# A change to a kernel

A Trainium2 kernel in raw Bass. Each change is traced through the code before it is run; then its result is given, and at the end why.

## The inputs

From the reference program:

~~~python
D_MODEL = 1024
BATCH = 1
SEQ = 1024
DEPTH = 2
N_META = 16
HEAD_DIM = 128
HA = 4
HB = 4
DA = HA * HEAD_DIM
DB = HB * HEAD_DIM
CONV_WIDTH = 4
CHUNK = 64
Q_BLOCK = 128
W_IN_COLS = 4 * DA + 2 * HA + 3 * DB
SSM_WIDTH = D_MODEL
GROUP = 16
N_GROUPS = SSM_WIDTH // GROUP
STATE = 64
D_FF = int(math.ceil(8 * D_MODEL / 3 / 256)) * 256
N_EVEN = (DEPTH + 1) // 2
N_ODD = DEPTH // 2
EPS = 1e-6
kernel_name = "hybrid_deltanet_stickbreak_s5_trunk"
~~~

The reference program's inputs, by name, type and shape:

~~~text
x: float32 [1, 1024, 1024]
meta_tokens: float32 [16, 1024]
norm_mix_pre: float32 [2, 1024]
norm_mix_post: float32 [2, 1024]
norm_ffn_pre: float32 [2, 1024]
norm_ffn_post: float32 [2, 1024]
ffn_w_gate: float32 [2, 1024, 2816]
ffn_w_up: float32 [2, 1024, 2816]
ffn_w_down: float32 [2, 2816, 1024]
hyb_w_in: float32 [1, 1024, 3592]
hyb_conv_w: float32 [1, 4, 1536]
dn_a_log: float32 [1, 4]
dn_dt_bias: float32 [1, 4]
dn_out_norm: float32 [1, 128]
hyb_w_out: float32 [1, 1024, 1024]
ssm_w_in: float32 [1, 1024, 1024]
ssm_lambda_re: float32 [1, 64, 64]
ssm_lambda_im: float32 [1, 64, 64]
ssm_log_step: float32 [1, 64]
ssm_b_re: float32 [1, 64, 64, 16]
ssm_b_im: float32 [1, 64, 64, 16]
ssm_c_re: float32 [1, 64, 16, 64]
ssm_c_im: float32 [1, 64, 16, 64]
ssm_d: float32 [1, 1024]
ssm_w_glu: float32 [1, 1024, 2048]
~~~

## The kernel

This version passes the check below. Parts that the changes do not touch are left out, as marked.

~~~python
from contextlib import ExitStack
import numpy as np
import concourse.bass as bass
from concourse import mybir
F32 = mybir.dt.float32
F32R = mybir.dt.float32r
I32 = mybir.dt.int32
ALU = mybir.AluOpType
ACT = mybir.ActivationFunctionType
P = 128
N_META, SEQ, D = 16, 1024, 1024
T = N_META + SEQ
KT = D // P
HEADS = 4
# ... lines 15 to 21 left out
BLOCKS = (T + P - 1) // P
# ... lines 23 to 41 left out
STREAM = [
# ... lines 43 to 45 left out
    ("w_out_b", 1, [2, 3, 4, 5, 0, 1]),
# ... lines 47 to 60 left out
HB = P // 2
# ... lines 62 to 76 left out
GROUPS_BEFORE = {"gates": 0, "in_proj": 3, "w_out_a": 87, "w_out_b": 93, "ssm_in": 111, "glu_a": 135, "glu_b": 147}
# ... lines 78 to 84 left out
def turn_group(g):
    hd, i = divmod(g, BLOCKS)
    return 3 + hd * (3 + sum(HEAD_GROUPS)) + sum(HEAD_GROUPS[0:i]) + (3 if i > V_AT and hd < HEADS - 1 else 0)
# ... lines 88 to 127 left out
def dn_views(carve):
    v = {"rows": carve(0, T_ROWS), "cols": carve(T_ROWS, BLOCKS, HEADS), "state": carve(1188, 512)}
    for s in range(2):
# ... lines 131 to 135 left out
        pair = lambda i, half: carve(at + 512 * i + 256 * half, HEADS, HB)
        v[s]["x"], v[s]["xt"] = pair(9, 0), pair(9, 1)
        v[s]["m"] = [pair(11, half) for half in range(2)]
        v[s]["p"] = pair(12, 0)
        v[s]["kd"], v[s]["kd_off"] = pair(14, 0), pair(14, 1)
# ... lines 141 to 253 left out
def trunk(nc, xT, wstream, small_in, const_in, s5_in, outT):
    with ExitStack() as ctx:
# ... lines 256 to 294 left out
        psum = ctx.enter_context(nc.psum_tensor("psum", [P, 8, 512], F32))
        bank = [psum[:, i, :] for i in range(8)]
# ... lines 297 to 302 left out
        def over_heads(m):
            return m.rearrange("p (a c) -> p a c", a=1).to_broadcast([P, HEADS, HB])
        half_rows = [slice(0, HB), slice(HB, P)]
        def blocks2(b):
            return b[:, 0:HEADS * HB].rearrange("p (h c) -> p h c", h=HEADS)
        def h4(v):
            return v.rearrange("p (h c) -> p h c", h=HEADS)
# ... lines 310 to 316 left out
        group_done = sem("group_done")
        group_free = sem("group_free")
# ... lines 319 to 325 left out
        nm_high = sem("nm_high")
# ... lines 327 to 333 left out
        glu_mul = sem("glu_mul")
# ... lines 335 to 343 left out
        sk = {k: sem("sb_" + k) for k in (
            "loaded0", "loaded1", "stay_masked", "beta_masked", "z", "stay", "beta", "w", "w_t", "wt_sb", "o", "o_hi", "o_lo")}
# ... lines 346 to 384 left out
        def acc_complete(r, c, half):
            if r == 1:
                return group_free, 6 + GROUPS_BEFORE["w_out_b"] + 6 * (c + 1)
            if r == 3:
                return glu_mul, 3 + 15 + 3 * (c + 1)
# ... lines 390 to 399 left out
        def last_reader(name, i, slot):
# ... lines 401 to 405 left out
            if name == "ssm_in":
                return group_done, GROUPS_BEFORE[name] + (3 * slot + 15 if i else 8 + slot + 1)
            if name == "w_out_b" or (name == "glu_b" and i == 1):
                return group_done, GROUPS_BEFORE[name] + i * 18 + 12 + slot + 1
            at = GROUPS_BEFORE[name] + i * 12
# ... lines 411 to 415 left out
        def _(sp):
# ... lines 417 to 423 left out
            def load_out_weights(m, s):
                sp.dma_start(z["b"][s], s5_set[m][:, N_SET_A:N_SET_ALL]).then_inc(s5[f"b_loaded{s}"], 16)
            def load_u(m):
                if m >= U_BUFS:
                    sp.wait_ge(s5["y"], m - U_BUFS + 1)
                if m < 4:
                    sp.wait_ge(u_stored[m], 16 * 2)
                else:
                    sp.wait_ge(u_moved[m % 2], 16 * (m // 2 - 1))
                sp.dma_start(s5_u_in[m % U_BUFS].rearrange("p g j -> p (g j)"),
                             s5_u[m].rearrange("t (c g) j -> (t c) (g j)", g=GPT)).then_inc(s5[f"u_loaded{m % U_BUFS}"], 16)
            def load_y(m):
                sp.wait_ge(s5["y_stored"], 16 * (m + 2))
                sp.wait_ge(s5["gelu"], m + 1)
                sp.dma_start(z["yh"].rearrange("p (r j) -> p r j", r=CH),
                             s5_y[m].rearrange("(r c) (g j) -> (c g) r j", r=CH, g=GPT)
                             ).then_inc(s5["y_loaded"], 16)
            def copy_toeplitz(m):
                sp.wait_ge(s5["k_stored"], (m + 2) * (16 * CH))
                for t in range(CH):
                    sp.dma_start(s5_set[m][t * G_CH:t * G_CH + G_CH, A_TOEPLITZ:N_SET_ALL].rearrange("c (g w) -> c g w", g=GPT),
                                 s5_k[:, m, :, t * G_CH:t * G_CH + P]).then_inc(s5["t_stored"], 16)
            def s5_first_loads(m):
                load_phases(m)
                load_out_weights(m, m)
                load_u(m)
            def s5_tile(m):
                s = m % 2
                if m + 4 < KT:
                    sp.wait_ge(s5["v"], m + 1)
                    load_win(m + 4)
                if m + 2 < KT:
                    sp.wait_ge(s5["x"], m + 1)
                    load_phases(m + 2)
                if m:
# ... lines 459 to 467 stand in the diff
                a, n = CUTS[c]
                sp.dma_start(first_h[c][:, :, 0:n], xT[:, :, a:a + n]).then_inc(first_loaded[c], 16)
            for at, end in ((C_INCL, C_LEVEL), (C_SEL, N_CONST_USED)):
                sp.dma_start(const[:, at:end], const_in[:, at:end]).then_inc(zeros_written, 16)
            masks = lambda x: x.rearrange("p (l c) -> p l c", c=P)
            for half, r in enumerate(half_rows):
                cols = slice(HB * half, HB * half + HB)
                at, end = C_LEVEL, C_LEVEL + P * (LEVELS - 1)
                sp.dma_start(masks(const[r, at:end])[:, :, 0:HB], masks(const_in[r, at:end])[:, :, cols]
                             ).then_inc(zeros_written, 16)
                sp.dma_start(const[r, end:end + HB], const_in[r, C_ID:C_ID + P][:, cols]).then_inc(zeros_written, 16)
            def by_channel(name, slab):
                return slab.rearrange("(g c) w -> c g w", g=GPT) if name[0:3] == "glu" else slab
            for name, count, slots in STREAM:
                base = first_slab(name)
                def load(i, name=name, slots=slots, base=base, js=range(SLOTS)):
                    for j, slot in list(enumerate(slots))[js.start:js.stop]:
                        n = base + i * len(slots) + j
                        sp.wait_ge(split_done, n + 1)
                        sp.dma_start(stage[:, slot % 2, :], by_channel(name, wstream[n])
                                     ).then_inc(stage_loaded[slot % 2], 16)
                if name == "ssm_in":
                    load(0)
                    sp.wait_ge(s5["set_stored"], 16 * KT + 16)
                    sp.wait_ge(x_ready, 14)
                    load_win(0)
                    load_win(1)
                    load(1, js=range(0, 2))
                    sp.sem_inc(s5["gelu"], 1)
                    sp.wait_ge(x_ready, 18)
                    sp.wait_ge(s5["t_stored"], 16 * CH * KT)
# ... lines 499 to 528 left out
        def _(pool):
# ... lines 530 to 540 left out
                        pool.wait_ge(*last_reader(before, i - 1, slot))
                    elif slot in last_of:
                        pool.wait_ge(*last_reader(*last_of[slot], slot))
                    if name == "glu_a" and j == 3:
                        pool.wait_ge(s5["x"], KT)
                    if name == "in_proj" and before is None and j in (1, 2):
                        pool.wait_ge(x_ready, 4 if j == 1 else 6)
                    per_block = lambda w: w.rearrange("p (k c) -> p k c", c=P)
                    if name == "ssm_in":
                        per_block = lambda w: w.rearrange("p (k c g) -> p k c g", c=G_CH, g=GPT)
                        src = stage[:, h, :].rearrange("p (k g c) -> p k c g", c=G_CH, g=GPT)
                        ones_block = ones.rearrange("p (a c g) -> p a c g", a=1, c=G_CH).to_broadcast([P, KT, G_CH, GPT])
                    else:
                        src, ones_block = per_block(stage[:, h, :]), all_ones
                    pool.tensor_tensor(per_block(w_hi[:, slot, :]), src, ones_block, ALU.mult).then_inc(high_split, 1)
                    pool.wait_ge(high_split, n + 1)
                    pool.tensor_tensor(per_block(w_lo[:, slot, :]), src, per_block(w_hi[:, slot, :]).bitcast(F32),
                                       ALU.subtract).then_inc(split_done, 1)
            all_ones = ones.rearrange("p (a c) -> p a c", a=1).to_broadcast([P, KT, P])
            pool.wait_ge(params_loaded, 32)
            def mask_diagonals():
                sv = sb_views(carve)
                for g in range(HEADS * BLOCKS):
                    q0, nq, nk = query_block(g % BLOCKS)
                    stay, beta = sv["stay"][g % 2][0:nq, q0:nk], sv["beta"][g % 3][0:nq, q0:nk]
                    pool.wait_ge(sk["stay"], g + 1)
                    pool.affine_select(stay, stay, [[-1, nq]], ALU.is_gt, 1.0, base=0, channel_multiplier=1
                                       ).then_inc(sk["stay_masked"], 1)
                    pool.wait_ge(sk["beta"], g + 1)
                    pool.affine_select(beta, beta, [[-1, nq]], ALU.is_gt, 0.0, base=0, channel_multiplier=1
                                       ).then_inc(sk["beta_masked"], 1)
# ... lines 572 to 577 stand in the diff
                elif count > 2:
                    with pool.Fori(1, count) as i:
                        split(name, slots, i, name)
                for slot in slots:
                    last_of[slot] = (name, count - 1)
        @block.tensor
        def _(pe):
            mm = pe.matmul
            def gemm(out, slot, k, xk, cut, first, last, hi=x_hi, lo=x_lo):
                a, n = cut
                wk = slice(k * P, k * P + P)
                mm(out[:, 0:n], w_hi[:, slot, wk], hi[:, xk, a:a + n], start=first, stop=False)
                mm(out[:, 0:n], w_hi[:, slot, wk], lo[:, xk, a:a + n], start=False, stop=False)
                return mm(out[:, 0:n], w_lo[:, slot, wk], hi[:, xk, a:a + n], start=False, stop=last)
            def tile_groups(name, i, group0, js=None):
                _, slots = slots_of(name)
                for j, slot in list(enumerate(slots))[js or slice(None)]:
                    pe.wait_ge(split_done, split_value(name, i, j))
                    for c, cut in enumerate(CUTS):
                        g = group0 + (i * len(slots) + j) * len(CUTS) + c
                        pe.wait_ge(group_free, g + 1)
                        for k in range(KT):
                            last = gemm(bank[(j * len(CUTS) + c) % 6], slot, k, k, cut, k == 0, k == KT - 1)
                        last.then_inc(group_done, 1)
            def halved_gemm(out, slot, cut, piece):
                a, n = cut
                for k in range(KT):
                    if k % 4 == 0:
                        pe.wait_ge(nm_high, 2 * piece + k // 4 + 1)
                    wk = slice(k * P, k * P + P)
                    mm(out[:, 0:n], w_hi[:, slot, wk], x_hi[:, k, a:a + n], start=k == 0, stop=False)
# ... lines 609 to 618 left out
            def cut_groups(name, i, group0, c, places):
                _, slots = slots_of(name)
                for p in places:
                    j = out_tile(c, p)
                    pe.wait_ge(split_done, split_value(name, i, j))
                    pe.wait_ge(group_free, group0 + len(slots) * c + p + 1)
# ... lines 625 to 627 left out
            def glu_groups(name, i, item, pair, c, parts=(0, 1)):
                _, slots = slots_of(name)
                for v in parts:
                    pe.wait_ge(split_done, split_value(name, i, 2 * pair + v))
                    if v == 0:
                        pe.wait_ge(glu_mul, item + 1)
                    for k in range(KT):
                        last = gemm(glu_bank(item, v), slots[2 * pair + v], k, k, LATE_CUTS[c], k == 0, k == KT - 1)
                    last.then_inc(group_done, 1)
            def norm_sum(r, c, m):
                n = cuts_of(r)[c][1]
                e = norm_event(r, c, m)
                sums, sq = sums_of(r, c), first_sq[c] if r == 0 else sq_halves
                if r == 0:
                    if c == 2:
                        pe.wait_ge(nm_normed, 2)
                elif r == 4 and c == 2:
                    pe.wait_ge(act_f32, 12 * PAIRS + 1)
                elif r == 4 and c:
                    pe.wait_ge(nm_resid, 2 * (3 * (r - 1) + c))
                elif r and not m:
                    pe.wait_ge(nm_normed, 2 * (3 * r + c))
                elif r:
                    pe.wait_ge(nm_resid, 2 * (3 * (r - 1) + c + 1))
                planes = KT // 2 if folded(r) else KT
                if folded(r):
                    pe.wait_ge(nm_folded, fold_event(r, c, m) + 1)
                for k in range(planes):
                    if k % 4 == 0 and not folded(r):
                        pe.wait_ge(nm_square, 2 * e + k // 4 + 1)
                    last = mm(sums[:, 0:n], ones, sq[k // 4][:, k % 4, 0:n], start=(k == 0), stop=(k == planes - 1))
                last.then_inc(nm_sum, 1)
# ... lines 660 to 672 left out
                    last = mm(o, zb["m"][1][:, q, :], zb["cc"][1][:, q, :, :], start=False, stop=True)
                last.then_inc(s5["k"], 1)
            def ffn(layer, r):
                name = f"ffn{layer}"
                base = layer * PAIRS
                def hidden(i, c, f, piece=None, between=None):
                    pe.wait_ge(split_done, split_value(name, i, 2 * f + 1))
                    step = (base + i) * 6 + 2 * c + f
                    pe.wait_ge(act_f32, step + 1)
                    for s in (2 * f, 2 * f + 1):
                        if s % 2 and between is not None:
                            norm_sum(*between)
                        if s == 0 and piece is not None:
                            last = halved_gemm(bank[s], s, cuts_of(r)[c], piece)
                            continue
                        for k in range(KT):
                            last = gemm(bank[s], s, k, k, cuts_of(r)[c], k == 0, k == KT - 1)
                    last.then_inc(gu_done, 1)
                def down(i, c):
                    pe.wait_ge(act_ready, (base + i) * 6 + 2 * c + 2)
                    for m in range(KT):
                        if m % 4 == 0:
                            pe.wait_ge(split_done, split_value(name, i, 4 + m // 4))
                        pe.wait_ge(down_free, (base + i) * 24 + c * 8 + m + 1)
                        b = bank[4 + (8 * c + m) % DOWN_BANKS]
                        slot = 4 + m // 4
                        for kk in range(2):
                            last = gemm(b, slot, kk * 4 + m % 4, kk, cuts_of(r)[c], kk == 0, kk == 1, act_hi, act_lo)
                        last.then_inc(down_done, 1)
                def pair(i):
                    for c in range(3):
# ... lines 704 to 714 stand in the diff
                down(0, 1)
                down(0, 2)
                with pe.Fori(1, end - 1) as i:
                    for c in range(3):
                        hidden(i, c, 0)
                        if layer == 0 and c == 1:
                            build_turn(i - 1, 0)
                        hidden(i, c, 1)
                        if layer == 0 and c == 1:
                            build_turn(i - 1, 1)
                    if layer == 0:
                        build_k(i - 1)
                    for c in range(3):
                        down(i, c)
                pair(end - 1)
                down(end - 1, 0)
                down(end - 1, 1)
                hidden(end, 0, 0)
                hidden(end, 0, 1)
                down(end - 1, 2)
                hidden(end, 1, 0)
                down(end, 0)
                hidden(end, 1, 1)
                norm_sum(r + 1, 0, 0)
                hidden(end, 2, 0)
                down(end, 1)
                if r + 1 < 4:
                    norm_sum(r + 1, 0, 1)
                hidden(end, 2, 1)
                norm_sum(r + 1, 1, 0)
                down(end, 2)
                if r + 1 == 4:
                    norm_sum(4, 2, 0)
            pe.wait_ge(params_loaded, 32)
            for c in range(3):
                norm_sum(0, c, 1)
            pe.wait_ge(group_free, 6)
# ... lines 752 to 766 left out
            def in_proj_steps(first, count):
                for at in range(first, first + count):
# ... lines 769 to 772 left out
                    if k == 0:
                        if c == 0:
                            pe.wait_ge(split_done, split_value("in_proj", i, j))
                        pe.wait_ge(group_free, g + 1 if tile == 0 else 6 + g)
# ... lines 777 to 782 left out
            b_p, b_up, b_t, b_s0, b_s1, b_x, b_y, b_z = (
                bank[0], up_bank[:, 0:HEADS * HB], up_bank[:, HEADS * HB:2 * HEADS * HB], *bank[3:8])
            def heads(f):
                for h in range(HEADS):
# ... lines 787 to 827 left out
            def dn_level_p(n, lev):
# ... lines 829 to 836 left out
                if lev == LEVELS - 1:
                    pe.wait_ge(dn["kd"], n + 1)
                    low, high = half_rows
                    for h in range(HEADS):
                        last = mm(o[high, h, :], w["kd_off"][low, h, :], w["x"][low, h, :], start=True, stop=True)
                else:
                    pe.wait_ge(dn["masked"], masked_event(n, lev) + 1)
                    for h in range(HEADS):
# ... lines 845 to 847 left out
            def dn_level_up(n, lev):
# ... lines 849 to 858 left out
                if lev == LEVELS - 1:
                    low, high = half_rows
                    for h in range(HEADS):
                        last = mm(o[low, h, :], w["p"][high, h, :], h4(w["u"])[high, h, HB:P], start=True, stop=True)
                if lev < end and lev < LEVELS - 2:
                    for h in range(HEADS):
                        for r in half_rows:
                            last = mm(o[r, h, :], w["xt"][r, h, :], w["p"][r, h, :], start=True, stop=True)
                if lev == LEVELS - 2:
                    low = half_rows[0]
                    for h in range(HEADS):
                        mm(o[low, h, :], w["xt"][low, h, :], w["p"][low, h, :], start=True, stop=True)
                if lev == min(end, LEVELS - 2):
                    for h in range(HEADS):
# ... lines 873 to 959 left out
            def sb_values(hd):
                pe.wait_ge(sk[f"loaded{hd % 2}"], 48 * (hd // 2 + 1))
                for n, j0 in enumerate(range(0, BLOCKS, 4)):
                    g = value_group(hd) + n
                    if g > 1:
                        pe.wait_ge(sk["wt_sb"], g - 1)
# ... lines 966 to 969 left out
                    last.then_inc(sk["w_t"], 1)
            def sb_scores(g):
                hd, i = divmod(g, BLOCKS)
                q0, nq, nk = query_block(i)
                if i == 0:
                    pe.wait_ge(sk[f"loaded{hd % 2}"], 48 * (hd // 2 + 1))
                if g > 1:
                    pe.wait_ge(sk["beta"], g if i in (0, BLOCKS - 1) else g - 1)
# ... lines 978 to 982 left out
                last.then_inc(sk["z"], 1)
            def sb_turn(g):
                _, nq, nk = query_block(g % BLOCKS)
                pe.wait_ge(sk["w"], g + 1)
                for n, j0 in enumerate(range(0, g % BLOCKS + 1, 4)):
                    t = turn_group(g) + n
                    pe.wait_ge(sk["wt_sb"], t - 1)
                    for j in range(j0, min(j0 + 4, g % BLOCKS + 1)):
                        w = min(P, nk - j * P)
                        last = pe.transpose(bank[4 + t % 2][0:w, j % 4 * P:j % 4 * P + nq],
                                            sv["beta"][g % 3][0:nq, j * P:j * P + w], ident[0:nq, 0:nq])
                    last.then_inc(sk["w_t"], 1)
            def sb_out(g):
                hd, i = divmod(g, BLOCKS)
                _, nq, nk = query_block(i)
                pe.wait_ge(sk["wt_sb"], turn_group(g) + HEAD_GROUPS[i])
                if g > 1:
                    pe.wait_ge(sk["o_lo"], g - 1)
                for j in range(i + 1):
                    w = min(P, nk - j * P)
                    last = mm(bank[6 + g % 2][:, 0:nq], sv["vt"][hd % 2][0:w, j * P:j * P + P],
                              sv["wt"][g % 2][0:w, j, 0:nq], start=(j == 0), stop=(j == i))
                last.then_inc(sk["o"], 1)
            pe.wait_ge(group_free, 6 + GATE_GROUPS + len(CUTS) * N_PROJ)
            sb_values(0)
            sb_scores(0)
            sb_scores(1)
            for g in range(HEADS * BLOCKS):
                sb_turn(g)
                if g + 2 < HEADS * BLOCKS:
                    sb_scores(g + 2)
                sb_out(g)
                if g % BLOCKS == V_AT and g // BLOCKS < HEADS - 1:
                    sb_values(g // BLOCKS + 1)
            pe.wait_ge(dn["out"], 2)
            pe.wait_ge(sk["o_lo"], HEADS * BLOCKS)
            tile_groups("w_out_a", 0, GROUPS_BEFORE["w_out_a"])
            g0 = GROUPS_BEFORE["w_out_b"]
            cut_groups("w_out_b", 0, g0, 0, range(6))
            for c in (1, 2):
# ... lines 1023 to 1029 stand in the diff
                    pe.wait_ge(split_done, split_value("ssm_in", i, j))
                    g = GROUPS_BEFORE["ssm_in"] + 12 * i + 4 * c + j
                    pe.wait_ge(group_free, g + 1)
                    if (i, j) == (0, 0):
                        halved_gemm(bank[4 * c % 6], 0, CUTS[c], 6 + c).then_inc(group_done, 1)
                        continue
                    for k in range(KT):
                        last = gemm(bank[(4 * c + j) % 6], j, k, k, CUTS[c], k == 0, k == KT - 1)
                    last.then_inc(group_done, 1)
            def ssm_late(hs):
                for h in hs:
                    j, c = divmod(h, 3)
                    if c == 0:
                        pe.wait_ge(split_done, split_value("ssm_in", 1, j))
                    if h > 1:
                        pe.wait_ge(group_free, 6 + GROUPS_BEFORE["ssm_in"] + 12 + h - 1)
                    for k in range(KT):
                        last = gemm(bank[6 + h % 2], j, k, k, CUTS[c], k == 0, k == KT - 1)
                    last.then_inc(group_done, 1)
            ssm_piece(0, 0, (0, 1))
            norm_sum(2, 1, 1)
            ssm_piece(0, 0, (2,))
            norm_sum(2, 2, 0)
            ssm_piece(0, 0, (3,))
            ssm_piece(0, 1, (0,))
            norm_sum(2, 2, 1)
            ssm_piece(0, 1, (1, 2, 3))
            ssm_piece(0, 2)
            z = s5_views(carve)
            def s5_states(m):
                win = z["win"][m % 4]
                pe.wait_ge(s5[f"win_loaded{m % 4}"], 16 * (m // 4 + 1))
# ... lines 1062 to 1100 left out
            pe.wait_ge(group_free, 6 + GROUPS_BEFORE["ssm_in"] + 12)
# ... lines 1102 to 1109 left out
            s5_states(3)
            ssm_late((7, 8))
            s5_outputs(2)
            s5_states(4)
            ssm_late((9,))
            s5_outputs(3)
            ssm_late((10,))
            s5_states(5)
            ssm_late((11,))
            s5_outputs(4)
            s5_states(6)
            s5_outputs(5)
            pe.wait_ge(group_free, 6 + GROUPS_BEFORE["glu_a"])
            glu_steps((2,), range(0, 2))
            s5_states(7)
            s5_outputs(6)
            glu_steps((2,), range(2, 4))
            pe.wait_ge(s5["v_read"], KT + 1)
            glu_steps((0, 1), range(0, 4))
            s5_outputs(KT - 1)
            glu_steps((0, 1, 2), range(4, 6))
            pe.wait_ge(s5["y_sb"], KT + 1)
            glu_steps((5,), range(0, 6))
            glu_steps((0, 1, 2, 5), range(6, 7))
            glu_steps((0, 1, 2), range(7, 8))
            for t in range(3, 5):
                glu_groups("glu_a", 0, t, t // 3, t % 3)
            glu_steps((5,), range(7, 8))
            for t in range(9):
                glu_groups("glu_b", 0, 6 + t, t // 3, t % 3)
            for c in range(3):
# ... lines 1141 to 1147 stand in the diff
        def _(act):
            A = nc.scalar.activation
            eps_col = sb_eps[:, 0:1]
            ch = Chain(act, act_chain_sem)
            stream_in = [xT, xT, resid[0], resid[1], resid[2]]
            stream_out = [None, resid[0], resid[1], resid[2], outT]
            def norm_load(r, c):
                a, n = cuts_of(r)[c]
                if r == 4 and c == 2:
                    act.wait_ge(nm_stored[0], 16 * 7)
                elif r == 0:
                    pass
                elif c == 2:
                    act.wait_ge(x_ready, 2 * (3 * r + 1))
                elif r > 0:
                    act.wait_ge(x_ready, 2 * (3 * (r - 1) + (3 if c == 0 else 2)))
                act.dma_start(nv["h"][c % 2][:, :, 0:n], stream_in[r][:, :, a:a + n]).then_inc(nm_loaded[c % 2], 16)
            def norm_square(r, c, m):
                a, n = cuts_of(r)[c]
                e = norm_event(r, c, m)
                sq = first_sq[c] if r == 0 else sq_halves
                if r == 0:
                    act.wait_ge(first_loaded[c], 16)
                x = first_h[c][:, :, 0:n] if r == 0 else nv["h"][c % 2][:, :, 0:n] if m else acc[:, :, a:a + n]
                if r == 0 and c == 2:
                    act.wait_ge(nm_sum, 1)
                elif r:
                    act.wait_ge(nm_sum, e)
                for half in range(2):
                    ks = slice(4 * half, 4 * half + 4)
                    if r and not m:
# ... lines 1179 to 1208 left out
            for _i in range(6):
                act.sem_inc(group_free, 1)
# ... lines 1211 to 1232 left out
            for c, (a, n) in enumerate(CUTS):
# ... lines 1234 to 1236 left out
                A(ga[0:4, at:at + n], bank[3 + c][0:4, 0:n], ACT.Identity, bias=small[0:4, DT_BIAS:DT_BIAS + 1]
                  ).then_inc(group_free, 1)
# ... lines 1239 to 1241 left out
            def conv_tiles(i):
                for s in range(4):
# ... lines 1244 to 1246 left out
                    for c, (a, n) in enumerate(CUTS):
                        act.wait_ge(group_done, GATE_GROUPS + 3 * u + c + 1)
                        A(cb[par][:, 3 + a:3 + a + n], bank[(3 * s + c) % 6][:, 0:n], ACT.Copy).then_inc(group_free, 1)
# ... lines 1250 to 1254 left out
            def plain_tiles(tiles, func, scale=1.0):
                for u in tiles:
# ... lines 1257 to 1259 left out
                    for c, (a, n) in enumerate(CUTS):
                        act.wait_ge(group_done, GATE_GROUPS + 3 * u + c + 1)
                        last = A(po[par][:, a:a + n], bank[(3 * s + c) % 6][:, 0:n], func, scale=scale)
                        last.then_inc(group_free, 1)
                    act.wait_ge(group_free, 6 + GATE_GROUPS + 3 * u + 3)
# ... lines 1265 to 1269 left out
            act.wait_ge(group_free, 6 + GATE_GROUPS)
# ... lines 1271 to 1338 left out
            b_p, b_up, b_t, b_s0, b_s1, b_x, b_y, b_z = (
                bank[0], up_bank[:, 0:HEADS * HB], up_bank[:, HEADS * HB:2 * HEADS * HB], *bank[3:8])
# ... lines 1341 to 1343 left out
            def filled_evac(group):
# ... lines 1345 to 1351 left out
                A(filled_out[u % 2][:, a:a + n], (bank[c] if tile == 0 else fill_bank)[:, 0:n], ACT.Copy
                  ).then_inc(group_free, 1)
                if c == len(CUTS) - 1:
                    act.wait_ge(group_free, 6 + g + 1)
# ... lines 1356 to 1360 left out
            A(v["cols"][:, 0:8, :], bank[6].rearrange("p (a b) -> p a b", b=64)[:, :, 0:HEADS], ACT.Copy)
            A(v["cols"][:, 8, :], bank[7][:, 0:HEADS], ACT.Copy).then_inc(cols_ready, 1)
# ... lines 1363 to 1403 left out
            def dn_o_scale(n):
                w = v[n % 2]
                act.wait_ge(dn["o"], n + 1)
                for h in range(HEADS):
# ... lines 1408 to 1479 left out
            def load_head(hd):
                for m, x in ((SV, "v"), (SQ, "q"), (SK, "k")):
                    act.dma_start(sv[x][hd % 2], proj[m + hd][:, FRONT:T_ROWS]).then_inc(sk[f"loaded{hd % 2}"], 16)
# ... lines 1483 to 1495 left out
            def sb_value_evac(hd):
                for n, j0 in enumerate(range(0, BLOCKS, 4)):
                    act.wait_ge(sk["w_t"], value_group(hd) + n + 1)
                    r, w = (slice(0, P), 4 * P) if n < 2 else (slice(0, TAIL), P)
                    A(sv["vt"][hd % 2][r, j0 * P:j0 * P + w], bank[4 + (value_group(hd) + n) % 2][r, 0:w], ACT.Copy
                      ).then_inc(sk["wt_sb"], 1)
            def sb_gates(g):
# ... lines 1503 to 1505 left out
                act.wait_ge(sk["z"], g + 1)
                if g > 1:
                    act.wait_ge(sk["w"], g - 1)
                A(sv["stay"][g % 2][0:nq, 0:nk], z, ACT.Sigmoid, scale=-1.0).then_inc(sk["stay"], 1)
                if g > 2:
                    act.wait_ge(sk["w_t"], turn_group(g - 3) + HEAD_GROUPS[(g - 3) % BLOCKS])
                A(sv["beta"][g % 3][0:nq, 0:nk], z, ACT.Sigmoid).then_inc(sk["beta"], 1)
            def sb_evac(g):
                i = g % BLOCKS
                nq = query_block(i)[1]
                if g > 1:
                    act.wait_ge(sk["o"], g - 1)
                for n, j0 in enumerate(range(0, i + 1, 4)):
# ... lines 1519 to 1521 left out
                    act.wait_ge(sk["w_t"], t + 1)
                    A(sv["wt"][g % 2][k, j0:j0 + nj, 0:nq],
                      bank[4 + t % 2][k, 0:nj * P].rearrange("p (j q) -> p j q", j=nj)[:, :, 0:nq], ACT.Copy
                      ).then_inc(sk["wt_sb"], 1)
            def sb_high(g):
                q0, nq, _ = query_block(g % BLOCKS)
                act.wait_ge(sk["o"], g + 1)
                A(x_hi[:, HEADS + g // BLOCKS, q0:q0 + nq], bank[6 + g % 2][:, 0:nq], ACT.Copy).then_inc(sk["o_hi"], 1)
# ... lines 1530 to 1532 left out
            for g in range(HEADS * BLOCKS):
                sb_evac(g)
                if g + 2 < HEADS * BLOCKS:
                    sb_gates(g + 2)
                    if (g + 2) % BLOCKS == BLOCKS - 1 and g // BLOCKS < HEADS - 2:
# ... lines 1538 to 1542 left out
                if g % BLOCKS == V_AT and g // BLOCKS < HEADS - 1:
                    sb_value_evac(g // BLOCKS + 1)
            act.wait_ge(sk["o_lo"], HEADS * BLOCKS)
            norm_load(1, 0)
            norm_load(1, 1)
            def w_out_a():
                for s in range(2):
                    for c, (a, n) in enumerate(CUTS):
                        act.wait_ge(group_done, GROUPS_BEFORE["w_out_a"] + 3 * s + c + 1)
                        A(acc[:, s, a:a + n], bank[3 * s + c][:, 0:n], ACT.Copy).then_inc(group_free, 1)
            def w_out_b(c, places):
                a, n = CUTS[c]
                for p in places:
                    act.wait_ge(group_done, GROUPS_BEFORE["w_out_b"] + 6 * c + p + 1)
                    A(acc[:, 2 + out_tile(c, p), a:a + n], bank[p][:, 0:n], ACT.Copy).then_inc(group_free, 1)
            w_out_a()
            w_out_b(0, range(6))
            norm_square(1, 0, 0)
            w_out_b(1, (0, 1))
            norm_root(1, 0, 0)
            w_out_b(1, (2, 3))
            norm_square(1, 0, 1)
            norm_store(1, 0)
            w_out_b(1, (4, 5))
# ... lines 1567 to 1569 left out
            w_out_b(2, (0, 1))
            norm_root(1, 1, 0)
            norm_load(1, 2)
            w_out_b(2, (2, 3))
            norm_square(1, 1, 1)
            norm_store(1, 1)
            w_out_b(2, (4, 5))
# ... lines 1577 to 1579 left out
            def ffn(layer, r):
                base = layer * PAIRS
                gate, f = ffn_views(carve)
                def step(i, st, first=False):
                    a, n = cuts_of(r)[st // 2]
                    at = (base + i) * 6 + st
                    act.wait_ge(gu_done, at + 1)
                    act.wait_ge(act_f32, at + 1)
                    A(gate[st % 2][:, 0:n], bank[2 * (st % 2)][:, 0:n], ACT.Silu).then_inc(silu_done, 1)
                    act.wait_ge(act_f32, at + 3)
                    if not first:
                        act.wait_ge(down_done, (base + i - 1) * 24 + 8 * (st // 2 + 1) + 1)
                    A(act_hi[:, st % 2, a:a + n], f[st % 2][:, 0:n], ACT.Copy).then_inc(act_high, 1)
# ... lines 1593 to 1609 left out
                step(0, 0, True)
                norm_root(r, 2, 0)
                step(0, 1, True)
                norm_square(r, 2, 1)
                step(0, 2, True)
# ... lines 1615 to 1621 left out
                for st in (3, 4, 5):
                    step(0, st, True)
                if layer == 0:
# ... lines 1625 to 1629 left out
                    with act.Fori(1, end - 1) as i:
                        for st in range(6):
                            step(i, st)
# ... lines 1633 to 1636 left out
                    for st in range(3):
                        step(end - 1, st)
# ... lines 1639 to 1645 left out
                    for st in range(3, 6):
                        step(end - 1, st)
                else:
                    norm_load(r + 1, 0)
                    norm_load(r + 1, 1)
                    with act.Fori(1, end) as i:
                        for st in range(6):
                            step(i, st)
                for st in (0, 1, 2):
                    step(end, st)
                norm_square(r + 1, 0, 0)
                step(end, 3)
                norm_root(r + 1, 0, 0)
                step(end, 4)
                if r + 1 == 4:
# ... lines 1661 to 1663 left out
                    step(end, 5)
# ... lines 1665 to 1675 left out
                step(end, 5)
# ... lines 1677 to 1682 left out
            def ssm_evac(i, c, js):
                a, n = CUTS[c]
                for j in js:
                    g = GROUPS_BEFORE["ssm_in"] + 4 * c + j
                    act.wait_ge(group_done, g + 1)
                    A(u_third(j, c), bank[(4 * c + j) % 6][:, 0:n].rearrange("p (j s) -> p j s", s=CH),
                      ACT.Copy).then_inc(group_free, 1)
                    if c == 2:
                        act.wait_ge(group_free, 6 + g + 1)
                        act.dma_start(s5_u[j].rearrange("s c j -> c s j"), u_steps(j)).then_inc(u_stored[j], 16)
            def ssm_late_evac(hs):
                for h in hs:
                    j, c = divmod(h, 3)
                    a, n = CUTS[c]
                    g = GROUPS_BEFORE["ssm_in"] + 12 + h
# ... lines 1698 to 1700 left out
                    A(u_third(4 + j, c), bank[6 + h % 2][:, 0:n].rearrange("p (j s) -> p j s", s=CH),
                      ACT.Copy).then_inc(group_free, 1)
                    if c == 2:
                        act.wait_ge(group_free, 6 + g + 1)
# ... lines 1705 to 1780 left out
            def glu_sigmoid(items):
                for t in items:
                    n = LATE_CUTS[t % 3 if t < 15 else (t - 15) // 3][1]
                    act.wait_ge(group_done, GROUPS_BEFORE["glu_a"] + 2 * t + 2)
                    act.wait_ge(glu_mul, t + 2)
# ... lines 1786 to 1811 left out
        def _(dve):
# ... lines 1813 to 1865 left out
            for s_, k_ in ((act_f32, 2), (down_free, DOWN_BANKS), (conv_done, 2), (glu_mul, 3), (proj_out, 2)):
# ... lines 1867 to 1889 left out
            with dve.Fori(0, 3) as i:
                ch.enter(i, 0, 12)
                for s in range(4):
                    u, par = 4 * i + s, s % 2
                    dve.wait_ge(group_free, 6 + GATE_GROUPS + 3 * u + 3)
# ... lines 1895 to 2015 left out
            b_p, b_up, b_t, b_s0, b_s1, b_x, b_y, b_z = (
                bank[0], up_bank[:, 0:HEADS * HB], up_bank[:, HEADS * HB:2 * HEADS * HB], *bank[3:8])
# ... lines 2018 to 2023 left out
            def per_head(f):
                for h in range(HEADS):
                    last = f(h, slice(h * P, h * P + P))
                return last
            def dn_expo(n):
# ... lines 2029 to 2033 left out
                V.tensor_tensor(w["ecol"], h4(b_y)[:, :, P - 1], v["cols"][:, n, 0:HEADS], sub).then_inc(dn["expo"], 1)
# ... lines 2035 to 2225 left out
            def sb_weights(g):
# ... lines 2227 to 2229 left out
                dve.wait_ge(sk["stay_masked"], g + 1)
                ch(V.tensor_tensor_scan(rev, rev, rev, 1.0, mul, ALU.min))
                ch.sync()
                dve.wait_ge(sk["beta_masked"], g + 1)
                V.tensor_tensor(beta[0:nq, 0:nk - 1], beta[0:nq, 0:nk - 1], stay[0:nq, 1:nk], mul).then_inc(sk["w"], 1)
            def sb_low(g):
                q0, nq, _ = query_block(g % BLOCKS)
                dve.wait_ge(sk["o_hi"], g + 1)
                V.tensor_tensor(x_lo[:, HEADS + g // BLOCKS, q0:q0 + nq], bank[6 + g % 2][:, 0:nq],
                                x_hi[:, HEADS + g // BLOCKS, q0:q0 + nq].bitcast(F32), sub).then_inc(sk["o_lo"], 1)
            sb_weights(0)
            sb_weights(1)
            for g in range(HEADS * BLOCKS):
                if g + 2 < HEADS * BLOCKS:
# ... lines 2244 to 2246 left out
                    dn_low(g - 2)
            square_fold(1, 0, 0)
            for c in range(2):
                norm_post(1, c)
                square_fold(1, c, 1)
                norm_pre(1, c)
                square_fold(1, c + 1, 0)
                if c == 0:
                    norm_low(1, c)
            def ffn(layer, r):
                base = layer * PAIRS
                gate, f = ffn_views(carve)
                def step_product(i, st):
                    n = cuts_of(r)[st // 2][1]
                    at = (base + i) * 6 + st
                    dve.wait_ge(silu_done, at + 1)
                    V.tensor_tensor(f[st % 2][:, 0:n], gate[st % 2][:, 0:n], bank[2 * (st % 2) + 1][:, 0:n], mul
                                    ).then_inc(act_f32, 1)
                def step_low(i, st):
                    a, n = cuts_of(r)[st // 2]
                    at = (base + i) * 6 + st
                    dve.wait_ge(act_high, at + 1)
                    V.tensor_tensor(act_lo[:, st % 2, a:a + n], f[st % 2][:, 0:n],
                                    act_hi[:, st % 2, a:a + n].bitcast(F32), sub).then_inc(act_ready, 1)
                def step(i, st):
                    step_product(i, st)
                    step_low(i, st)
                def add_down(i, c, first=False, tiles=range(KT)):
                    a, n = cuts_of(r)[c]
                    for m in tiles:
                        dve.wait_ge(down_done, (base + i) * 24 + 8 * c + m + 2)
# ... lines 2278 to 2283 stand in the diff
                step_low(0, 0)
                norm_post_scale(r, 2, 0)
                norm_post_add(r, 2, 0)
                step(0, 1)
                norm_post_scale(r, 2, 1)
                norm_post_add(r, 2, 1)
                square_fold(r, 2, 1)
                step(0, 2)
                norm_pre(r, 2)
                norm_low(r, 2)
                step(0, 3)
                dve.wait_ge(down_free, base * 24 + DOWN_BANKS + KT)
                for st in (4, 5):
                    step(0, st)
                for c in (1, 2):
                    add_down(0, c, True)
                if layer == 0:
                    for x in zb["cc"]:
                        ch(V.memset(x, 0.0))
                    ch.sync()
                    with dve.Fori(1, end - 1) as i:
                        ch.enter(i, 1, BUILD_MARKS)
                        for st in range(6):
                            step(i, st)
                            if st == 0:
                                build_in(i - 1)
                            if st == 1:
                                build_out(i - 1)
                            if st == 2:
                                build_phases(i - 1)
                            if st == 5:
                                build_k(i - 1)
                        for c in range(3):
                            add_down(i, c)
# ... lines 2318 to 2330 stand in the diff
                add_down(end - 1, 2)
                step(end, 2)
                add_down(end, 0)
                if folded(r + 1):
                    square_fold(r + 1, 0, 0)
                step(end, 3)
                norm_post(r + 1, 0)
                step_product(end, 4)
                add_down(end, 1, tiles=range(0, 2))
                step_low(end, 4)
                add_down(end, 1, tiles=range(2, 6))
                if folded(r + 1):
                    square_fold(r + 1, 0, 1)
                add_down(end, 1, tiles=range(6, KT))
                if r + 1 == 4:
                    step(end, 5)
                    add_down(end, 2, tiles=range(0, 3))
                    norm_post_scale(4, 1, 0)
                    add_down(end, 2, tiles=range(3, 6))
                    norm_post_add(4, 1, 0)
                    add_down(end, 2, tiles=range(6, KT))
                    norm_post_scale(4, 1, 1)
                    norm_post_add(4, 1, 1)
                    norm_post(4, 2)
                    return
                norm_pre(r + 1, 0)
                step_product(end, 5)
                square_fold(r + 1, 1, 0)
                step_low(end, 5)
                add_down(end, 2, tiles=range(0, 3))
                norm_low(r + 1, 0, (0,))
                add_down(end, 2, tiles=range(3, 6))
                norm_low(r + 1, 0, (1,))
                add_down(end, 2, tiles=range(6, KT))
# ... lines 2365 to 2465 left out
            def glu_product(items):
                for t in items:
# ... lines 2468 to 2471 left out
                    V.tensor_tensor(acc[:, m, a:a + n], glu_bank(t, 0)[:, 0:n], gate[t % 2][:, 0:n], mul
                                    ).then_inc(glu_mul, 1)
# ... lines 2474 to 2486 left out
def kernel(**inputs):
# ... lines 2488 to 2495 left out
    def ffn_slabs(layer):
        gate, up = slabs(f["ffn_w_gate"][layer]), slabs(f["ffn_w_up"][layer])
        down = f["ffn_w_down"][layer].reshape(PAIRS, 2, P, 2, 512).transpose(0, 3, 2, 1, 4).reshape(PAIRS, 2, P, 1024)
# ... lines 2499 to 2503 left out
    da = HEADS * HD
# ... lines 2505 to 2529 left out
    for h in range(HEADS):
# ... lines 2531 to 2555 left out
~~~

## The check

Each version is built for the chip and then run in the instruction-level simulator with its race detector on. The run must end, and the outputs must be finite and agree with the reference within bounds. A version can fail by a data race, a semaphore race, a deadlock, NaN or inf, wrong values, a read of memory that it has not written, or a refusal by the build. The simulator fills memory that was never written with NaN and refuses most reads of bytes that still belong to an earlier tile.

## Change 1, to the kernel above

~~~diff
--- before.py
+++ after.py
@@ -459,9 +459,10 @@
                     load_y(m - 1)
                 if m + 2 < KT:
                     sp.wait_ge(s5["y"], m + 1)
-                    load_out_weights(m + 2, s)
                 if m and m + 3 < KT:
                     load_u(m + 3)
+                if m + 2 < KT:
+                    load_out_weights(m + 2, s)
             sp.dma_start(const[:, 0:2 * P], const_in[:, 0:2 * P]).then_inc(params_loaded, 16)
             sp.dma_start(small[:], small_in).then_inc(params_loaded, 16)
             for c in (1, 2):
@@ -572,6 +573,7 @@
             for name, count, slots in STREAM:
                 if name == "w_out_b":
                     mask_diagonals()
+                    pool.wait_ge(sk["o_lo"], HEADS * BLOCKS)
                 split(name, slots, 0, None)
                 if count == 2:
                     split(name, slots, 1, name)
@@ -704,11 +706,17 @@
                         hidden(i, c, 0)
                         hidden(i, c, 1)
                 end = PAIRS - 1
-                hidden(0, 0, 0, 3 * r)
-                norm_sum(r, 2, 0)
-                hidden(0, 0, 1)
+                if layer == 0:
+                    pe.wait_ge(group_free, 6 + GROUPS_BEFORE["w_out_b"] + 12 + 4)
+                else:
+                    pe.wait_ge(glu_mul, 3 + 22)
+                hidden(0, 0, 0, 3 * r, between=(r, 1, 1))
+                if layer == 1:
+                    pe.wait_ge(glu_mul, 3 + 23)
+                hidden(0, 0, 1, between=(r, 2, 0))
                 hidden(0, 1, 0, 3 * r + 1)
-                hidden(0, 1, 1, between=(r, 2, 1))
+                hidden(0, 1, 1)
+                norm_sum(r, 2, 1)
                 down(0, 0)
                 hidden(0, 2, 0, 3 * r + 2)
                 hidden(0, 2, 1)
@@ -1023,7 +1031,8 @@
                 cut_groups("w_out_b", 0, g0, c, (0, 1))
                 norm_sum(1, c - 1, 0)
                 cut_groups("w_out_b", 0, g0, c, (2, 3, 4, 5))
-                norm_sum(1, c - 1, 1)
+                if c == 1:
+                    norm_sum(1, 0, 1)
             ffn(0, 1)
             def ssm_piece(i, c, tiles=range(4)):
                 for j in tiles:
@@ -1141,7 +1150,7 @@
                 for pair in range(3):
                     item = 15 + 3 * c + pair
                     glu_groups("glu_b", 1, item, pair, c)
-                    if c and pair != 1:
+                    if c and (pair == 0 or (c, pair) == (1, 2)):
                         norm_sum(3, c - 1, pair // 2)
             ffn(1, 3)
         @block.scalar
@@ -2278,6 +2287,13 @@
                         o, src = acc[:, m, a:a + n], bank[4 + (8 * c + m) % DOWN_BANKS][:, 0:n]
                         last = V.tensor_copy(o, src) if first else V.tensor_tensor(o, o, src, add)
                         last.then_inc(down_free, 1)
+                def steps_and_first_down(i):
+                    for st in range(5):
+                        step(i, st)
+                    step_product(i, 5)
+                    add_down(i, 0, tiles=range(0, 2))
+                    step_low(i, 5)
+                    add_down(i, 0, tiles=range(2, KT))
                 end = PAIRS - 1
                 step_product(0, 0)
                 norm_low(r, 1)
@@ -2318,13 +2334,10 @@
                     ch.leave(end - 2)
                 else:
                     with dve.Fori(1, end - 1) as i:
-                        for st in range(6):
-                            step(i, st)
-                        for c in range(3):
+                        steps_and_first_down(i)
+                        for c in (1, 2):
                             add_down(i, c)
-                for st in range(6):
-                    step(end - 1, st)
-                add_down(end - 1, 0)
+                steps_and_first_down(end - 1)
                 add_down(end - 1, 1)
                 step(end, 0)
                 step(end, 1)
~~~

### Trace

1. Hunks in order.
 - SP `s5_tile`: `load_out_weights(m + 2, s)` moves behind `load_u(m + 3)`; buffers `z["b"][s]` and `s5_u_in`, semaphores `b_loaded`, `u_loaded`.
 - Pool: `pool.wait_ge(sk["o_lo"], HEADS * BLOCKS)` is added before the `w_out_b` split.
 - PE `ffn` head: waits on `group_free` 6+93+12+4 = 115 (layer 0) or `glu_mul` 25 and 26 (layer 1); `norm_sum(r,1,1)` moves inside `hidden(0,0,0)`, `norm_sum(r,2,0)` inside `hidden(0,0,1)`, `norm_sum(r,2,1)` behind `hidden(0,1,1)`.
 - PE `w_out_b` loop: `norm_sum(1,1,1)` leaves.
 - PE `glu_b` loop: `norm_sum(3,1,1)` leaves.
 - DVE: `steps_and_first_down` interleaves `add_down(i,0)` with step 5, for layer 1's loop and for item `end - 1` of both layers.

2. SP hunk. For m = 0..5 the wait `s5["y"] >= m+1` still precedes `load_out_weights(m+2, s)`, since both share the condition `m + 2 < KT`. Between them now stands `load_u(m+3)` for m = 1..4, which waits for `y >= m+3-U_BUFS+1` and for `u_stored` or `u_moved`. Could a wait in `load_u` depend on the delayed weights? `b_loaded` for m+2 is needed by outputs m+2. For m = 4, `load_u(7)` waits `u_moved[1] >= 32`, and m = 1 waits `u_stored[0..3] >= 32` for tile 4's branch: `u_moved[0] >= 16`. `u_moved` comes from late tiles, evacuated by ACT after PE's `ssm_late`. PE issues `ssm_late((11,))`, tile 7, after `s5_outputs(3)` and `s5_states(5)`, while SP in m = 4 already satisfied tile 5's weights in m = 3. Tile 6's weights (m = 4) are needed by `s5_outputs(6)`, after group 11. For m = 3, `load_u(6)` needs late groups up to (8,), which stand before `s5_outputs(2)`; tile 5's weights are needed later. For m = 2, `load_u(5)` needs group 5; tile 4's weights are later too. No cycle appears in the printed order.

3. Pool hunk. `mask_diagonals` ends with g = 35. Pool then waits for `o_lo` 36. `sb_low` on DVE needs `o_hi`, which needs PE `sb_out(g)`, which needs masks already issued and `vt`. The question is whether PE needs a `w_out_b` split before `o_lo` reaches 36. PE runs `pe.wait_ge(sk["o_lo"], HEADS * BLOCKS)` before `tile_groups("w_out_a", ...)`, so nothing of `w_out_b` is consumed earlier. SP's stage loads wait `split_done`, and DVE and ACT wait for no `w_out_b` split in printed lines. The wait only delays; 36 = 4·9 is the final count.

4. PE order of `norm_sum`. Events for each c follow m = 0, 1. Before: (1,0,0), (1,0,1), (1,1,0), (1,1,1), then (1,2,0), (1,2,1). The c = 1 loop trip issues (1,0,0) and (1,0,1); the c = 2 trip issues (1,1,0). In `ffn(0,1)`: (1,1,1) at s = 1 of `hidden(0,0,0)`, (1,2,0) at s = 3, (1,2,1) behind `hidden(0,1,1)`. Order and count hold. For r = 3: c = 1 gives pair 0 → (3,0,0) and pair 2 → (3,0,1); c = 2 gives pair 0 → (3,1,0), pair 2 excluded. Then (3,1,1), (3,2,0), (3,2,1). The same totals.

5. Banks that `hidden(0,0,0)` takes early. It writes banks 0 and 1; f = 1 writes banks 2 and 3. Earlier, `norm_sum(1,1,1)` stood in front and waited on `nm_square`, which ACT issues after the last `w_out_b` evacuations or among them. ACT order: `w_out_b(2, (0,1))`, root, load, `w_out_b(2,(2,3))`, `norm_square(1,1,1)`, store, `w_out_b(2,(4,5))`. Thus the old sum covered evacuations through place 3 of c = 2. The new wait is 6+93+6·2+4 = 115, evacuations through places 0..3. `group_free` starts from 6 increments, then one per group: places (2,0..3) are the groups 93+12+0..3, so their count is 6+93+16 = 115. All of banks 0..3 are therefore free. ✓ exactly the lost cover.

6. Layer 1: `glu_mul` starts at 3. `glu_groups` item t waits `glu_mul >= t+1`, so three banks pairs rotate. Items 15..23 are the last ones. `glu_mul >= 25` means item 21 done (3 + 22 items, 0..21); 26 means items 0..22. `glu_bank(item, v)` is left out; with three pairs over six banks, item t would take 2(t%3), 2(t%3)+1. Item 21 → banks 0,1; item 22 → banks 2,3; item 23 → 4,5. These numbers match the constants 25 and 26: `hidden(0,0,0)` writes banks 0,1 after item 21, f = 1 writes 2,3 after item 22. Does the ACT sigmoid reading of those banks also close? `glu_product` waits for the sigmoid, and it reads bank(t,0) while the sigmoid reads the other; product t follows its `gate`. That pairing is consistent with the passing PE wait `glu_mul >= item+1`. Bank 4,5 writes come in `down(0,0)`, which stands behind `act_ready` and `norm_sum(3,2,1)`; that sum needs the residual of c = 2, to which `norm_post` adds `acc`, so item 23's product.

7. Sums bank. `sums_of(r, c)` is left out. The moved `norm_sum(r,1,1)` sits between slot 0's and slot 1's accumulation. If sums used bank 0 or 1 the groups would clash, but `norm_sum(r,2,0)` and (r,2,1) already ran between hiddens and with `between`, and `glu`/`cut_groups` occupy banks 0..5, so sums of c = 0, 1 must lie in 6 or 7. `down` in bank 4 + (8c+m) % DOWN_BANKS comes after (r,2,1) in both versions.

8. Deadlock test at the head. `hidden(0,0,0)` with `piece` 3r uses `halved_gemm`, waiting `nm_high >= 2·3r + 1, +2` for c = 0 of x_hi. `nm_high` for c = 0 and the DVE's `norm_low(1, 0)` do not need the (1,1,1) sum. Then (1,1,1) is issued before slot 1's matmuls, with no wait on `gu_done`. ACT and DVE reach `norm_root(1,1,1)` and `norm_pre(1,1)` from it, then the square of (1,2,0). PE's s = 3 sum (1,2,0) is met before `gu_done` 2, and ACT meanwhile only needs `gu_done` 1 for step(0,0). `norm_sum(r,2,1)` behind `hidden(0,1,1)`: that hidden waits `act_f32` = base·6+4, from `step_product(0,1)`, which DVE issues before `norm_post_scale(r,2,1)`. ACT issues step(0,1), then the square (2,1), then step(0,2), which needs `gu_done` 3 only. No engine waits for the sum before PE gets there. For r = 3, `glu_mul` 25 is now met before (3,1,1); the DVE order of item 21 against `norm_pre(3,1)` is in left-out lines, so this stays unproved, with no printed line against it.

9. DVE hunk. In `steps_and_first_down(i)`, tiles 0 and 1 of `add_down(i,0)` wait `down_done` (base+i)·24+2 and +3. PE's `down(i,0)` needs `act_ready` (base+i)·6+2 only, from st = 0 and 1, and stands behind `hidden(i,2,1)`, whose `act_f32` wait is step+1 = (base+i)·6+6, reached by product st = 3 with the initial 2. So no wait there needs `step_low(i,5)`. `down(i,2)` needs +6, and DVE issues that low part before tiles 2..7. With m = 2..7, `down_free` is supplied by these adds in order.

10. Buffers of step 9. `f[1]` holds product 5 until `step_low(i,5)`; `add_down` writes only `acc` and reads down banks. `act_hi[:,1]` at c = 2 is guarded by ACT's `down_done` wait. `acc[:, m, c0]` was last written in item i−1; PE's `down(i,0)` waits `down_free`, which covers that write, so the read is ordered through `down_done`. For `end - 1`, the PE order `pair(end - 1)`, `down(end - 1, 0)` is the same. The printed `Chain` calls do not enclose these steps; counts `down_free` 8 per c and `act_ready` 6 per item are unchanged.

11. Weighing. The riskiest new access is `hidden(0,0,0)` and `hidden(0,0,1)` writing banks 0..3 before the (r,1,1) sum. `pe.wait_ge(group_free, 6 + GROUPS_BEFORE["w_out_b"] + 12 + 4)` closes it for layer 0, and `glu_mul` 25 and 26 close it for layer 1, given the rotation of three pairs. The Trainium skill (PSUM page) makes two engines in one bank × quadrant an error, so these counts decide. They come out exact. The remaining doubt lies in the left-out GLU order and `sums_of`. The forecast is that the version passes.

Verdict before the run: it passes the check (chance of passing: 82 in 100).

### Result

The version passed the check.

## Why change 1 passed

A near version failed with a data race:

~~~text
PsumBankConflict: PSUM bank conflict (core 0): PE WRITE(psum) and the earlier Activation READ(psum) both use PSUM bank 0, partitions 0-31, and nothing orders them: the earlier instruction is Activation instruction #647 and engine PE is only synchronized with Activation instructions through #645.
Prior Instruction I-13415 : ACT Activation wait:S[group_done]>=106 out=[dt.float32@area_set+6936:[[19264, 128], [1, 344]]] in=[dt.float32@psum_set:[[4096, 128], [1, 344]], 0, 1, 0] func=ActivationFunctionType.Copy  update:S[group_free]++1
[cut]
~~~

From that version to this one:

~~~diff
--- before.py
+++ after.py
@@ -707,5 +707,11 @@
                         hidden(i, c, 1)
                 end = PAIRS - 1
+                if layer == 0:
+                    pe.wait_ge(group_free, 6 + GROUPS_BEFORE["w_out_b"] + 12 + 4)
+                else:
+                    pe.wait_ge(glu_mul, 3 + 22)
                 hidden(0, 0, 0, 3 * r, between=(r, 1, 1))
+                if layer == 1:
+                    pe.wait_ge(glu_mul, 3 + 23)
                 hidden(0, 0, 1, between=(r, 2, 0))
                 hidden(0, 1, 0, 3 * r + 1)
~~~

The change moves `norm_sum(r, 1, 1)` from in front of the FFN's first matmuls into `hidden(0, 0, 0, 3 * r, between=(r, 1, 1))`, behind slot 0. In layer 0 the old sum could run only after the ACT square, which follows `w_out_b(2, (2, 3))`. Banks 0 to 3 were therefore already evacuated. Once the sum is moved, the last printed `group_free` wait is that of `cut_groups` at c = 2, p = 5: 93 + 12 + 5 + 1 = 111 = 6 + 105. That covers the evacuations only through c = 1.

The near version shows the gap. Its ACT instruction waits `group_done` >= 106 = 93 + 12 + 0 + 1, so it is the evacuation of bank 0 at c = 2, place 0, 344 columns wide. A PE write, likely slot 0's first matmul, has nothing ordering it after that read.

The passing version adds `pe.wait_ge(group_free, 6 + GROUPS_BEFORE["w_out_b"] + 12 + 4)`, which is 115: places 0 to 3 of c = 2, banks 0 to 3. In layer 1, `glu_mul` 25 covers products 0 to 21 and 26 covers products 0 to 22.

The rule comes from the message, and the Trainium skill's PSUM page agrees: two engines in one bank and quadrant must be ordered.

On a chip. No chip run of this version is shown, and a pass in the simulator leaves that open.

The trace in hindsight. The forecast was right. Step 5 decided it, with its count of 115; the near version's message confirms the hazard.

Step 2 is false in "m = 1 waits `u_stored[0..3] >= 32`": `load_u(4)` takes the other branch and waits `u_moved[0] >= 16`. No verdict rests on it.

Step 5's "waited on `nm_square`" holds only where `folded(r)` is false. Otherwise `norm_sum` waits `nm_folded`. The definition of `folded` is left out, but DVE calls `square_fold(1, 0, 0)`, so the fold wait is likely. The fold of that square would carry the same cover.

Step 6 guesses `glu_bank`, and step 7 guesses `sums_of`. Step 8 left the DVE order in layer 1 open. The pass shows that the checker found no fault there; it does not confirm the guessed definitions.

Step 11 is false where it has both `hidden(0,0,0)` and `hidden(0,0,1)` write banks 0..3 before the (r,1,1) sum. Only slot 0, in bank 0, is written before it; slots 1 to 3 come behind it, as steps 4 and 7 say. The verdict stands.

To carry over. When a sum or another waiting instruction is moved behind matmuls, list which PSUM evacuations its wait covered, and check that an explicit semaphore count now covers every bank that those matmuls write.
